# A change to a kernel

A Trainium2 kernel in Tile for eight cores. Each change is traced through the code before it is run; then its result is given, and at the end why.

## The inputs

From the reference program:

~~~python
D_MODEL = 2048
BATCH = 1
SEQ = 256
DEPTH = 1
HEAD_DIM = 128
SB_HEADS = 6
SB_BLOCK = 128
DIL_GROUPS = ((128, 1), (512, 4), (2048, 16))
DIL_HEADS_PER_GROUP = 2
DIL_HEADS = DIL_HEADS_PER_GROUP * len(DIL_GROUPS)
GLA_HEADS = 4
GLA_DK = 128
GLA_DV = 256
GLA_GATE_RANK = 16
GLA_GATE_TAU = 16.0
GLA_CHUNK = 64
N_BRANCH = 3
D_FF = -(-8 * D_MODEL // (3 * 256)) * 256
N_MOD = 6
EPS = 1e-6
SB_W = SB_HEADS * HEAD_DIM
DIL_W = DIL_HEADS * HEAD_DIM
DIL_OUT_W = DIL_HEADS_PER_GROUP * HEAD_DIM
GLA_QK_W = GLA_HEADS * GLA_DK
GLA_V_W = GLA_HEADS * GLA_DV
IN_SPLITS = (SB_W, SB_W, SB_W, DIL_W, DIL_W, DIL_W, GLA_QK_W, GLA_QK_W, GLA_V_W, GLA_V_W, GLA_GATE_RANK, N_BRANCH * D_MODEL)
IN_WIDTH = sum(IN_SPLITS)
kernel_name = "hybrid_sb_dilated_gla_adaln_block"
_drawn_inputs = setup_float32
def setup_float32(seed: int = 0) -> dict:
    key = jax.random.key(0)
    ks = jax.random.split(key, 20)
    L, D = DEPTH, D_MODEL
    def normal(k, shape, scale):
        return jax.random.normal(k, shape, jnp.float32) * scale
    return {
        "x": normal(ks[0], (BATCH, SEQ, D), 1.0),
        "c": normal(ks[1], (BATCH, D), 1.0),
        "w_ada": normal(ks[2], (L, D, N_MOD * D), 0.5 * D ** -0.5),
        "b_ada": normal(ks[3], (L, N_MOD * D), 0.02),
        "norm1_gain": 1.0 + normal(ks[4], (L, D), 0.02),
        "norm2_gain": 1.0 + normal(ks[5], (L, D), 0.02),
        "w_in": normal(ks[6], (L, D, IN_WIDTH), D ** -0.5),
        "sb_q_gain": 1.0 + normal(ks[7], (L, HEAD_DIM), 0.02),
        "sb_k_gain": 1.0 + normal(ks[8], (L, HEAD_DIM), 0.02),
        "dil_q_gain": 1.0 + normal(ks[9], (L, HEAD_DIM), 0.02),
        "dil_k_gain": 1.0 + normal(ks[10], (L, HEAD_DIM), 0.02),
        "w_gla_a": normal(ks[11], (L, GLA_GATE_RANK, GLA_QK_W), GLA_GATE_RANK ** -0.5),
        "b_gla_a": normal(ks[12], (L, GLA_QK_W), 0.02),
        "gla_out_gain": 1.0 + normal(ks[13], (L, GLA_DV), 0.02),
        "w_br_sb": normal(ks[14], (L, SB_W, D), SB_W ** -0.5),
        "w_br_dil": normal(ks[15], (L, DIL_OUT_W, D), DIL_OUT_W ** -0.5),
        "w_br_gla": normal(ks[16], (L, GLA_V_W, D), GLA_V_W ** -0.5),
        "w_out": normal(ks[17], (L, D, D), D ** -0.5),
        "w_ffn_in": normal(ks[18], (L, D, 2 * D_FF), D ** -0.5),
        "w_ffn_out": normal(ks[19], (L, D_FF, D), D_FF ** -0.5),
    }
def setup_float32(seed=0):
    import zlib
    import numpy as np
    out = dict(_drawn_inputs(seed))
    spreads = {}
    factors = {'norm1_gain': 8.0,
     'norm2_gain': 8.0,
     'sb_q_gain': 28.673,
     'sb_k_gain': 30.827,
     'dil_q_gain': 8.0,
     'dil_k_gain': 8.0,
     'w_gla_a': 2.965,
     'b_gla_a': 41.957,
     'gla_out_gain': 8.0}
    for name, (base, spread) in spreads.items():
        noise = np.random.default_rng([zlib.crc32(name.encode()), seed]).standard_normal(out[name].shape)
        drawn = base * np.exp(spread * noise) if base else spread * noise
        out[name] = __import__('jax').numpy.asarray(drawn.astype(out[name].dtype))
    for name, factor in factors.items():
        out[name] = (out[name] * factor).astype(out[name].dtype)
    return out
def setup_inputs():
    return {k: jnp.asarray(v).astype(jnp.bfloat16) for k, v in setup_float32(0).items()}
~~~

## The kernel

This version passes the check below. Parts that the changes do not touch are left out, as marked.

~~~python
from contextlib import ExitStack
import concourse.bass as bass
from concourse import mybir
C8 = ("core_a", "core_b", "hbm")
AF = mybir.ActivationFunctionType
ALU = mybir.AluOpType
AX = mybir.AxisListType
bf = mybir.dt.bfloat16
f32 = mybir.dt.float32
i32 = mybir.dt.int32
EPS = 1e-6
G = [list(range(8))]
DF = 5632
DFC = 704
GATE0 = 7696
def input_shard_spec():
    return {
        "w_br_sb": (None, None, C8),
        "w_br_dil": (None, None, C8),
        "w_br_gla": (None, None, C8),
        "w_out": (None, None, C8),
        "w_ffn_out": (None, C8, None),
        "norm2_gain": (None, C8),
    }
def kernel(tc, ins, outs):
    nc = tc.nc
    out = outs[0]
    V, S, P, T, SP = nc.vector, nc.scalar, nc.gpsimd, nc.tensor, nc.sync
    x = ins["x"][0]
    w_ada = ins["w_ada"][0]
    w_in = ins["w_in"][0]
    w_fi = ins["w_ffn_in"][0]
    w_fo = ins["w_ffn_out"][0]
    with tc.sbuf_pool(name="w", bufs=1) as wp, tc.sbuf_pool(name="s", bufs=1) as sp, \
            tc.psum_pool(name="ps", bufs=4) as pp, ExitStack() as es:
        es.enter_context(tc.manual_schedule(engines={mybir.EngineType.SP}))
        pps = [None]
        cnt = [0]
        def ps():
            cnt[0] += 1
            if pps[0] is not None and cnt[0] % 2:
                return pps[0].tile([128, 512], f32, name="pb")
            return pp.tile([128, 512], f32, name="ps")
        cur = [sp]
        tps = []
        class _TP:
            def tile(self, *a, **k):
                return tps[-1].tile(*a, **k)
        tp = _TP()
        pre = ExitStack()
        xpool = pre.enter_context(tc.sbuf_pool(name="xpre", bufs=1))
        def st(shape, name, dt=f32):
            return cur[-1].tile(shape, dt, name=name)
        ada_t = [wp.tile([128, 16, 256], bf, name=f"ada{i}") for i in range(4)]
        AW = wp.tile([128, 16, 1152], bf, name="AW")
        GW = wp.tile([128, 3, 16, 256], bf, name="GW")
        BR = wp.tile([128, 16, 256], bf, name="BR")
        WO = wp.tile([128, 16, 256], bf, name="WO")
        FI = wp.tile([128, 16, 1408], bf, name="FI")
        hist = []
        depth = [0]
        def ld(o, i):
            d = SP.dma_start(out=o, in_=i)
            hist.append(d.ins)
            if depth[0] and len(hist) > depth[0]:
                tc.add_manual_dep(d.ins, hist[-1 - depth[0]].name,
                                  mybir.DependencyInfo(mybir.DependencyClass.Sync, mybir.DependencyReason.DATA))
        def kp(ap):
            return ap.rearrange("(k p) n -> p k n", p=128)
        apos = [0]
        def al(shape, dt=f32):
            n = 1
            for d in shape[1:]:
                n *= d
            w = n * (2 if dt == f32 else 1)
            v = FI[:].rearrange("p k n -> p (k n)")[:, 18432 - apos[0] - w:18432 - apos[0]]
            apos[0] += w
            if dt == f32:
                v = v.bitcast(f32)
            if len(shape) == 3:
                v = v.rearrange("p (a b) -> p a b", a=shape[1])
            return v
        cw = xpool.tile([16, 128], bf, name="cw")
        n1w = xpool.tile([16, 128], bf, name="n1w")
        ba = xpool.tile([6, 256], bf, name="ba")
        gw = xpool.tile([5, 128], bf, name="gw")
        ng = xpool.tile([2, 256], bf, name="ng")
        x32 = xpool.tile([128, 512], bf, name="x32")
        xn = FI[:].rearrange("p k n -> p (k n)")[:, 18432:22528].rearrange("p (b d) -> p b d", b=2)
        xs = st([128, 2, 256], "xs", bf)
        wga_b = st([16, 128], "wga_b", bf)
        S.dma_start(out=cw[:], in_=ins["c"].rearrange("o (k p) -> (o k) p", p=128))
        S.dma_start(out=n1w[:], in_=ins["norm1_gain"].rearrange("o (k p) -> (o k) p", p=128))
        def ldx(e, q):
            e.dma_start(out=xn[:, :, q * 512:(q + 1) * 512],
                        in_=x[:, q * 512:(q + 1) * 512].rearrange("(b p) d -> p b d", p=128))
        ldx(S, 0)
        S.preload_act_table_set("natural_log_exp_and_others")
        pid = SP.partition_id()
        def load_ada(t, j, parts=2):
            src = kp(w_ada[:, bass.ds(pid * 256 + j * 2048, 256)])
            n = 16 // parts
            for i in range(parts):
                ld(t[:, i * n:(i + 1) * n, :], src[:, i * n:(i + 1) * n, :])
        SP.dma_start(out=x32[:], in_=x[bass.ds(pid * 32, 32), :].rearrange("t (q f) -> (t q) f", q=4))
        load_ada(ada_t[0], 1)
        SP.dma_start(out=ba[:], in_=ins["b_ada"].rearrange("o (j n) -> (o j) n", j=6)[:, bass.ds(pid * 256, 256)])
        load_ada(ada_t[1], 0)
        pid = nc.partition_id()
        hd = pid % 4
        for i, nm in enumerate(("sb_q_gain", "sb_k_gain", "dil_q_gain", "dil_k_gain")):
            P.dma_start(out=gw[i:i + 1, :], in_=ins[nm][:, :])
        P.dma_start(out=ng[0:1, :], in_=ins["norm2_gain"][:, :])
        P.dma_start(out=ng[1:2, :], in_=ins["gla_out_gain"][:, :])
        P.dma_start(out=gw[4:5, :], in_=ins["b_gla_a"][:, bass.ds(hd * 128, 128)])
        P.dma_start(out=wga_b[:], in_=ins["w_gla_a"][0][:, bass.ds(hd * 128, 128)])
        P.dma_start(out=xs[:], in_=x[:, bass.ds(pid * 256, 256)].rearrange("(b p) d -> p b d", p=128))
        ones_f = st([128, 256], "ones_f")
        V.memset(ones_f[:], 1.0)
        ones_b = st([128, 128], "ones_b", bf)
        V.memset(ones_b[:], 1.0)
        eps_t = st([128, 1], "eps_t")
        V.memset(eps_t[:], EPS)
        id_f = st([128, 128], "id_f")
        P.affine_select(out=id_f[:], in_=ones_f[:, 0:128], pattern=[[-1, 128]], compare_op=ALU.is_equal,
# ... lines 126 to 128 left out
        sel = st([128, 32], "sel")
        P.affine_select(out=sel[:], in_=ones_f[:, 0:32], pattern=[[-4, 32]], compare_op=ALU.is_ge,
                        fill=0.0, base=0, channel_multiplier=1)
        P.affine_select(out=sel[:], in_=sel[:], pattern=[[4, 32]], compare_op=ALU.is_ge,
                        fill=0.0, base=3, channel_multiplier=-1)
# ... lines 134 to 136 left out
        def ptb():
            return ps()[:].bitcast(bf)
# ... lines 139 to 148 left out
        pv = ptb()
# ... lines 150 to 152 left out
        vT = st([128, 28], "vT")
        V.tensor_copy(vT[:], pv[:, 0:28])
        baT = vT[:, 16:28].rearrange("p (m j) -> p j m", m=2)
        def ada_mm(t):
            p = ps()
            for m in range(2):
                for k in range(16):
                    T.matmul(p[:, m:m + 1], lhsT=t[:, k, m * 128:(m + 1) * 128], rhs=sc[:, k:k + 1],
                             start=k == 0, stop=k == 15)
            return p
        def bada(j):
            return baT[:, j, :]
        def allgather(dst, src):
            with tc.collective(replica_groups=G, shared_outs=[dst], sems=1) as cc:
                (recv,) = cc.sems
                pat = "R p f -> S p R f"
                inc = cc.remote_dma_broadcast_einops(dst, src, remote_sem=recv, repeat=pat)
                cc.wait_inc(recv, inc, acquire=[dst])
        def alltoall(dst, src):
            with tc.collective(replica_groups=G, shared_outs=[dst], sems=1) as cc:
                (recv,) = cc.sems
                inc = cc.remote_dma_broadcast_einops(dst, src, remote_sem=recv, rearrange="R p S f -> S p R f")
                cc.wait_inc(recv, inc, acquire=[dst])
        m_ss = st([128, 1], "m_ss")
        e_ss = st([128, 8, 1], "e_ss")
        junk = xpool.tile([128, 512], bf, name="junk")
        S.activation(junk[:], x32[:], AF.Square, accum_out=m_ss[:])
        allgather(e_ss[:], m_ss[:])
        m_ada = st([128, 4], "m_ada")
        e_ada = st([128, 8, 4], "e_ada")
        pj = ada_mm(ada_t[0])
        V.tensor_tensor(m_ada[:, 2:4], pj[:, 0:2], bada(1), op=ALU.add)
        pj = ada_mm(ada_t[1])
        V.tensor_tensor(m_ada[:, 0:2], pj[:, 0:2], bada(0), op=ALU.add)
        V.tensor_copy(xn[:, 0, 512:514], m_ada[:, 0:2])
        allgather(e_ada[:], m_ada[:])
        smat = xpool.tile([128, 8, 32], f32, name="smat")
        V.tensor_tensor(smat[:], sel[:].unsqueeze(1).to_broadcast([128, 8, 32]),
                        e_ss[:].to_broadcast([128, 8, 32]), op=ALU.mult)
        smf = smat[:].rearrange("p r t -> p (r t)")
        pS = ps()
        T.matmul(pS[:, 0:256], lhsT=ones_f[:, 0:128], rhs=smf, start=True, stop=True)
        for tb in range(2):
            T.matmul(pS[:, 256 + tb:257 + tb], lhsT=smf[:, tb * 128:(tb + 1) * 128], rhs=ones_f[:, 0:1],
                     start=True, stop=True)
        L1 = st([128, 258], "L1")
        S.activation(L1[:], pS[:, 0:258], AF.Ln, scale=1.0 / 2048, bias=eps_t[:])
        invr = xpool.tile([128, 256], f32, name="invr")
        S.activation(invr[:], L1[:, 0:256], AF.Exp, scale=0.5)
        rstd = st([128, 258], "rstd")
        S.activation(rstd[:], L1[:], AF.Exp, scale=-0.5)
        nrstd = st([128, 256], "nrstd")
        V.tensor_scalar_mul(nrstd[:], rstd[:, 0:256], -1.0)
        erow = st([128, 256], "erow", bf)
        V.scalar_tensor_tensor(erow[:], invr[:], EPS, invr[:], op0=ALU.mult, op1=ALU.mult)
        pv = ps()
        gTw = st([5, 128], "gTw")
        V.tensor_copy(gTw[:], gw[:])
        ngw = st([2, 256], "ngw")
        V.tensor_copy(ngw[:], ng[:])
        T.transpose(pv[:, 0:5], gTw[:], id_f[0:5, 0:5])
        for m in range(2):
            T.transpose(pv[:, 6 + 2 * m:8 + 2 * m], ngw[:, m * 128:(m + 1) * 128], id_f[0:2, 0:2])
        gT = st([128, 5], "gT")
        V.tensor_copy(gT[:], pv[:, 0:5])
        nT = st([128, 2, 2], "nT")
        V.tensor_copy(nT[:], pv[:, 6:10].rearrange("p (m w) -> p w m", m=2))
        a1 = st([128, 16], "a1")
        V.scalar_tensor_tensor(a1[:].rearrange("p (r m) -> p r m", r=8), e_ada[:, :, 2:4], 1.0,
                               vT[:, 0:16].rearrange("p (r m) -> p r m", r=8), op0=ALU.add, op1=ALU.mult)
        sh1 = st([128, 16], "sh1")
        V.tensor_copy(sh1[:].rearrange("p (r m) -> p r m", r=8), e_ada[:, :, 0:2])
        h = st([128, 16, 256], "h", bf)
        pxs = [None] * 4
        def xtrans(q):
            for kk in range(4):
                k = q * 4 + kk
                for tb in range(2):
                    T.transpose(pxs[q][:, kk * 256 + tb * 128:kk * 256 + (tb + 1) * 128],
                                xn[:, tb, k * 128:(k + 1) * 128], id_b[:])
        def make_h(q):
            for kk in range(4):
                k = q * 4 + kk
                t = tp.tile([128, 256], f32, name="ht")
                S.activation(t[:], invr[:], AF.Copy, scale=sh1[:, k:k + 1])
                V.scalar_tensor_tensor(h[:, k, :], pxs[q][:, kk * 256:(kk + 1) * 256], a1[:, k:k + 1], t[:],
                                       op0=ALU.mult, op1=ALU.add)
        sg = st([128, 3, 2, 256], "sg")
        def load_gates():
            for b in range(3):
                src = kp(w_in[:, bass.ds(pid * 256 + GATE0 + b * 2048, 256)])
                for i in range(2):
                    SP.dma_start(out=GW[:, b, i * 8:(i + 1) * 8, :], in_=src[:, i * 8:(i + 1) * 8, :])
        def gate(b, m):
            p = ps()
            for k in range(16):
                T.matmul(p[:, 0:256], lhsT=GW[:, b, k, m * 128:(m + 1) * 128], rhs=h[:, k, :], start=k == 0, stop=k == 15)
            g = tp.tile([128, 256], f32, name="gt")
            V.tensor_tensor(g[:], p[:, 0:256], nrstd[:], op=ALU.mult)
            V.tensor_scalar_min(g[:], g[:], 43.0)
            S.activation(g[:], g[:], AF.Exp)
            S.activation(g[:], g[:], AF.Ln, bias=1.0)
            S.activation(sg[:, b, m, :], g[:], AF.Exp, scale=-1.0)
        def wave(cols, first=False):
            if first:
                xe = ExitStack()
                xtp = xe.enter_context(tc.psum_pool(name="xt", bufs=4))
                for q in range(4):
                    pxs[q] = xtp.tile([128, 1024], bf, name="xt")
                xtrans(0)
                xtrans(1)
            pl = [pp.tile([128, 512], f32, name="ps") for _ in cols]
            for k in range(16):
                if first and k % 4 == 0:
                    make_h(k // 4)
                    if 0 < k < 12:
                        xtrans(k // 4 + 1)
                for p, (lo, w) in zip(pl, cols):
                    T.matmul(p[0:w, 0:256], lhsT=AW[:, k, lo:lo + w], rhs=h[:, k, :], start=k == 0, stop=k == 15)
            if first:
                xe.close()
            return pl
        def vnat(lo, w, dst):
            for tb in range(2):
                p = ps()
                for k in range(16):
                    T.matmul(p[:, 0:w], lhsT=h[:, k, tb * 128:(tb + 1) * 128], rhs=AW[:, k, lo:lo + w],
                             start=k == 0, stop=k == 15)
                S.activation(dst[:, tb, :], p[:, 0:w], AF.Copy, scale=rstd[:, 256 + tb:257 + tb])
        def load_cols(pieces, cuts, wx=False):
            for n, (lo, hi) in enumerate(zip(cuts[:-1], cuts[1:])):
                for dlo, src in pieces:
                    SP.dma_start(out=AW[:, lo:hi, dlo:dlo + src.shape[1]], in_=kp(src)[:, lo:hi, :])
                if wx and n < 3:
                    ldx(SP, n + 1)
        def qk_ss(p):
            sq = tp.tile([128, 256], bf, name="sq")
            S.activation(sq[:], p[:, 0:256], AF.Square)
            p2 = ps2()
            T.matmul(p2[:, 0:256], lhsT=ones_b[:], rhs=sq[:], start=True, stop=False)
            T.matmul(p2[:, 0:256], lhsT=ones_b[:], rhs=erow[:], start=False, stop=True)
            return p2
        def qk_fin(p, p2, gain, qh):
            r = tp.tile([128, 256], f32, name="qkr")
            S.activation(r[:], p2[:, 0:256], AF.Ln, scale=1.0 / 128)
            S.activation(r[:], r[:], AF.Exp, scale=-0.5)
            V.scalar_tensor_tensor(qh, p[:, 0:256], gain, r[:], op0=ALU.mult, op1=ALU.mult)
        def ps2():
            return pps[0].tile([128, 512], f32, name="pb")
        def common_qkv(gcol):
            gq = st([128, 2], "gq")
            V.tensor_scalar_mul(gq[:, 0:1], gT[:, gcol:gcol + 1], 128.0 ** -0.5)
            V.tensor_copy(gq[:, 1:2], gT[:, gcol + 1:gcol + 2])
            qk = al([128, 6, 256])
            pl = wave([(i * 128, 128) for i in range(4)], first=True)
            open_ps(arm_pb)
            vv = st([128, 2, 384], "vv", bf)
            p45 = []
            for i in range(4, 6):
                p = ps2()
                for k in range(16):
                    T.matmul(p[:, 0:256], lhsT=AW[:, k, i * 128:(i + 1) * 128], rhs=h[:, k, :], start=k == 0, stop=k == 15)
                p45.append(p)
                for n in (2 * i - 8, 2 * i - 7):
                    p2 = qk_ss(pl[n])
                    qk_fin(pl[n], p2, gq[:, 1:2] if n >= 3 else gq[:, 0:1], qk[:, n, :])
            pv_ = []
            for tb in range(2):
                p = pp.tile([128, 512], f32, name="ps")
                for k in range(16):
                    T.matmul(p[:, 0:384], lhsT=h[:, k, tb * 128:(tb + 1) * 128], rhs=AW[:, k, 768:1152],
                             start=k == 0, stop=k == 15)
                p2 = qk_ss(p45[tb])
                qk_fin(p45[tb], p2, gq[:, 1:2], qk[:, 4 + tb, :])
                S.activation(vv[:, tb, :], p[:, 0:384], AF.Copy, scale=rstd[:, 256 + tb:257 + tb])
            return qk, vv
        def arm_sb():
            i = pid % 2
            def c(base, lo, n):
                return w_in[:, bass.ds(i * 384 + (base + lo), n)]
            CU = (0, 2, 6, 10, 16)
# ... lines 334 to 344 left out
            U = st([128, 128], "U", bf)
# ... lines 346 to 349 left out
            def f_z(hh):
# ... lines 351 to 354 left out
                az = tp.tile([128, 384], f32, name="az")
# ... lines 356 to 358 left out
                sps = tp.tile([128, 384], f32, name="sps")
                V.scalar_tensor_tensor(sps[:], z[:, 0:384], 0.0, az[:], op0=ALU.max, op1=ALU.add)
                lr = tp.tile([128, 384], bf, name="lr")
                V.tensor_tensor(lr[:], sps[:], nm[:].rearrange("p a b -> p (a b)"), op=ALU.mult)
                lb = tp.tile([128, 384], f32, name="lb")
                V.tensor_tensor(lb[:], z[:, 0:384], sps[:], op=ALU.subtract)
                st8[hh] = [lr, lb]
            def f_a(hh):
# ... lines 367 to 373 left out
                w = tp.tile([128, 384], bf, name="wsb")
# ... lines 375 to 378 left out
            def f_o(hh):
                w = st8[hh]
                o = ps()
                vs = [vv[:, tb, hh * 128:(hh + 1) * 128] for tb in range(2)]
                T.matmul(o[:, 0:128], lhsT=vs[0], rhs=w[:, 0:128], start=True, stop=True)
                T.matmul(o[:, 128:256], lhsT=vs[0], rhs=w[:, 128:256], start=True, stop=False)
                T.matmul(o[:, 128:256], lhsT=vs[1], rhs=w[:, 256:384], start=False, stop=True)
                V.tensor_copy(mo[0][:, hh, :], o[:, 0:128])
                V.tensor_copy(mo[1][:, hh, :], o[:, 128:256])
# ... lines 388 to 399 left out
        def arm_dil(j):
            def c(base, g):
                return w_in[:, base + (2 * g + j) * 128:base + (2 * g + j) * 128 + 128]
# ... lines 403 to 424 left out
            PT = st([128, 3, 384], "PT", bf)
            prs = []
            for tb in range(2):
                W = 128 + 128 * tb
# ... lines 429 to 463 left out
        def arm_gla():
            def c(base, n):
                return w_in[:, bass.ds(hd * n + base, n)]
# ... lines 467 to 470 left out
            LV = (64, 32, 16, 8)
# ... lines 472 to 499 left out
            R = rstd[:, 0:256]
# ... lines 501 to 532 left out
            D = tp.tile([128, 256], f32, name="Dl")
            V.tensor_scalar(D[:], cum[:], cum[:, 127:128], None, op0=ALU.subtract)
            E = D
# ... lines 536 to 545 left out
            D0 = tp.tile([128, 256], f32, name="Dl")
# ... lines 547 to 562 left out
            for b in LV:
                n = 128 // b
                cv = cum[:].rearrange("p (n b) -> p n b", b=2 * b)
                Dl = tp.tile([128, 256], f32, name="Dl")
# ... lines 567 to 570 left out
                def hv(t, o):
                    return t[:].rearrange("p (n b) -> p n b", b=2 * b)[:, :, o:o + b]
# ... lines 573 to 578 left out
                tl = tp.tile([128, 2, 128], bf, name="tl")
# ... lines 580 to 597 left out
            for m in range(2):
                V.tensor_tensor(rs[:, m, :], rs[:, m, :], ro[:], op=ALU.mult)
                for hf in range(2):
                    V.scalar_tensor_tensor(mo[hf][:, m, :], o[:, m * 256 + hf * 128:m * 256 + hf * 128 + 128],
                                           nT[:, 1, m:m + 1], rs[:, m, hf * 128:(hf + 1) * 128],
                                           op0=ALU.mult, op1=ALU.mult)
        arm_pb = [None]
        def open_ps(a_):
            pps[0] = a_[0].enter_context(tc.psum_pool(name="pb", bufs=4))
        role = pid // 4 + pid // 6 + pid // 7
        snap = (tps[:], cur[:])
        for arm in tc.Switch(role, 4, hint="role"):
            with tc.sbuf_pool(name=f"arm{arm}", bufs=1) as ap_, \
                    tc.sbuf_pool(name=f"tarm{arm}", bufs=2) as at_, ExitStack() as ae:
                cur.append(ap_)
                tps.append(at_)
                arm_pb[0] = ae
                pps[0] = None
# ... lines 616 to 627 left out
        for i in range(2):
            ld(BR[:, i * 3:i * 3 + 3, :], kp(ins["w_br_sb"][0])[:, i * 3:i * 3 + 3, :])
        ld(BR[:, 6:8, :], kp(ins["w_br_dil"][0]))
        for i in range(2):
            ld(BR[:, 8 + i * 4:12 + i * 4, :], kp(ins["w_br_gla"][0])[:, i * 4:i * 4 + 4, :])
        load_ada(ada_t[2], 2, 4)
        for i in range(4):
            ld(WO[:, i * 4:(i + 1) * 4, :], kp(ins["w_out"][0])[:, i * 4:(i + 1) * 4, :])
        load_ada(ada_t[3], 4, 4)
        load_ada(ada_t[0], 3, 4)
        gsrc = kp(w_fi[:, bass.ds(pid * DFC, DFC)])
        usrc = kp(w_fi[:, bass.ds(pid * DFC + DF, DFC)])
        for i in range(8):
            ks_ = slice(i * 2, i * 2 + 2)
            ld(FI[:, ks_, 0:640], gsrc[:, ks_, 0:640])
            ld(FI[:, ks_, 640:1280], usrc[:, ks_, 0:640])
        ld(FI[:, :, 1280:1344], gsrc[:, :, 640:704])
        ld(FI[:, :, 1344:1408], usrc[:, :, 640:704])
        load_ada(ada_t[1], 5, 4)
        FO = AW[:].rearrange("p k n -> p (k n)")[:, 0:12288].rearrange("p (c n) -> p c n", c=6)
        P.memset(FO[64:128, 5, :], 0.0)
        for c in range(5):
            ld(FO[:, c, :], w_fo[c * 128:(c + 1) * 128, :])
        ld(FO[0:64, 5, :], w_fo[640:704, :])
        post = es.enter_context(tc.sbuf_pool(name="post", bufs=1))
        cur.append(post)
        tps.append(es.enter_context(tc.sbuf_pool(name="tpost", bufs=2)))
        pps[0] = es.enter_context(tc.psum_pool(name="pbx", bufs=4))
        AWf = AW[:].rearrange("p k n -> p (k n)")
        GWf = GW[:].rearrange("p b k n -> p (b k n)")
        def gv(i):
            return GWf[:, i * 2048:(i + 1) * 2048].rearrange("p (r f) -> p r f", r=8)
# ... lines 660 to 663 left out
        ex = [t[:].rearrange("p k n -> p (k n)")[:, 0:2112].rearrange("p (r a t) -> p r a t", r=8, a=2)
              for t in (BR, ada_t[2])]
        my = [st([128, 2, 128], f"my{hf}", bf) for hf in range(2)]
        mx1 = [st([128, 2, 132], f"mx{hf}", bf) for hf in range(2)]
        x1 = st([128, 2, 256], "x1")
        for hf in range(2):
            P.memset(mx1[hf][:], 0.0)
        def fl(t):
            return t[:].rearrange("p a b -> p (a b)")
        def fl4(t):
            return t[:].rearrange("p r a b -> p r (a b)")
        for hf in range(2):
            allgather(eo[hf].rearrange("p r a t -> p r (a t)"), fl(mo[hf]))
        gate(1, 1)
        gate(2, 0)
        gate(2, 1)
        px = ps()[:].bitcast(bf)
        for m in range(2):
            for tb in range(2):
                T.transpose(px[:, m * 256 + tb * 128:m * 256 + (tb + 1) * 128], xs[:, tb, m * 128:(m + 1) * 128], id_b[:])
        xT = st([128, 2, 256], "xT", bf)
        V.tensor_copy(xT[:], px[:, 0:512].rearrange("p (m t) -> p m t", m=2))
        g1 = st([128, 2], "g1")
        pj = ada_mm(ada_t[2])
        V.tensor_tensor(g1[:], pj[:, 0:2], bada(2), op=ALU.add)
        for hf in range(2):
            tsl = slice(hf * 128, hf * 128 + 128)
            prod = []
            for b in range(3):
                p = ps()
# ... lines 694 to 703 left out
                t = tp.tile([128, 2, 128], f32, name=f"yb{b}")
                V.tensor_tensor(t[:], p[:, 0:256].rearrange("p (m t) -> p m t", m=2), sg[:, b, :, tsl], op=ALU.mult)
                prod.append(t)
            V.tensor_tensor(prod[0][:], prod[0][:], prod[1][:], op=ALU.add)
            V.tensor_tensor(my[hf][:], prod[0][:], prod[2][:], op=ALU.add)
            allgather(ey[hf].rearrange("p r a t -> p r (a t)"), fl(my[hf]))
        s2 = st([128, 2], "s2")
        pj = ada_mm(ada_t[3])
        V.tensor_tensor(s2[:], pj[:, 0:2], bada(4), op=ALU.add)
        a2 = st([128, 2], "a2")
        V.scalar_tensor_tensor(a2[:], s2[:], 1.0, nT[:, 0, :], op0=ALU.add, op1=ALU.mult)
        pj = ada_mm(ada_t[0])
        for hf in range(2):
            V.tensor_tensor(mx1[hf][:, :, 128:129].rearrange("p m o -> p (m o)"), pj[:, 0:2], bada(3), op=ALU.add)
        for hf in range(2):
# ... lines 719 to 724 left out
            sqx = tp.tile([128, 2, 128], bf, name="sqx")
            for m in range(2):
                V.scalar_tensor_tensor(x1[:, m, tsl], p[:, m * 128:(m + 1) * 128], g1[:, m:m + 1], xT[:, m, tsl],
                                       op0=ALU.mult, op1=ALU.add)
                S.activation(mx1[hf][:, m, 0:128], x1[:, m, tsl], AF.Copy, scale=a2[:, m:m + 1])
            S.activation(sqx[:], x1[:, :, tsl], AF.Square)
            p2 = ps()
            for m in range(2):
                T.matmul(p2[:, 0:1], lhsT=sqx[:, m, :], rhs=ones_b[:, 0:1], start=m == 0, stop=m == 1)
            V.tensor_copy(mx1[hf][:, 0, 130:131], p2[:, 0:1])
            V.tensor_tensor(mx1[hf][:, 0, 131:132], p2[:, 0:1], mx1[hf][:, 0, 130:131], op=ALU.subtract)
            allgather(ex[hf].rearrange("p r a t -> p r (a t)"), fl(mx1[hf]))
        pj = ada_mm(ada_t[1])
        g2 = st([128, 2], "g2")
        V.tensor_tensor(g2[:], pj[:, 0:2], bada(5), op=ALU.add)
        g2d = st([128, 256], "g2d")
        for m in range(2):
            V.tensor_scalar_mul(g2d[:, m * 128:(m + 1) * 128], id_f[:], g2[:, m:m + 1])
        pg = ps()
        T.matmul(pg[:, 0:256], lhsT=ones_f[:, 0:128], rhs=g2d[:], start=True, stop=True)
# ... lines 745 to 747 left out
        for hf in range(2):
# ... lines 749 to 752 left out
        bsb = st([128, 11], "bsb")
# ... lines 754 to 758 left out
        ub = st([128, 1], "ub")
        for hf in range(2):
            P.memset(act[hf][:], 0.0)
        for hf in range(2):
            e = ex[hf]
            tot = st([128, 1], f"tot{hf}")
            V.reduce_sum(tot[:], e[:, :, 0, 130:132], axis=AX.XY)
            dg = tp.tile([128, 128], f32, name="dg")
            V.tensor_scalar_mul(dg[:], id_f[:], tot[:])
            p = ps()
            T.matmul(p[:, 0:128], lhsT=ones_f[:, 0:128], rhs=dg[:], start=True, stop=True)
            r2 = st([128, 128], f"r2{hf}")
            S.activation(r2[:], p[:, 0:128], AF.Ln, scale=1.0 / 2048, bias=eps_t[:])
            S.activation(r2[:], r2[:], AF.Exp, scale=-0.5)
            N = 129 if hf == 0 else 128
            def blk(ci):
                p = ps()
                for k in range(16):
                    T.matmul(p[:, 0:N], lhsT=FI[:, k, ci * 128:(ci + 1) * 128], rhs=e[:, k // 2, k % 2, 0:N],
                             start=k == 0, stop=k == 15)
                if hf == 0:
                    V.tensor_copy(bsb[:, ci:ci + 1], p[:, 128:129])
                t = tp.tile([128, 128], f32, name="ft")
                V.tensor_tensor(t[:], p[:, 0:128], r2[:], op=ALU.mult)
                return t
            for ci in range(5):
                tg = blk(ci)
                tu = blk(5 + ci)
                S.activation(tg[:], tg[:], AF.Silu, bias=bsb[:, ci:ci + 1])
                V.scalar_tensor_tensor(act[hf][:, ci, :], tu[:], bsb[:, 5 + ci:6 + ci], tg[:], op0=ALU.add, op1=ALU.mult)
            tt = blk(10)
            if hf == 0:
                V.tensor_copy(ub[0:64, :], bsb[64:128, 10:11])
            tu = tp.tile([64, 128], f32, name="ftu")
            V.tensor_copy(tu[:], tt[64:128, :])
            S.activation(tt[0:64, :], tt[0:64, :], AF.Silu, bias=bsb[0:64, 10:11])
            V.scalar_tensor_tensor(act[hf][0:64, 5, :], tu[:], ub[0:64, :], tt[0:64, :], op0=ALU.add, op1=ALU.mult)
            for n in range(4):
                p = ps()
                for c in range(6):
                    T.matmul(p[:, 0:512], lhsT=act[hf][:, c, :], rhs=FO[:, c, n * 512:(n + 1) * 512],
                             start=c == 0, stop=c == 5)
                dst = mp[hf][:, 2 * n:2 * n + 2, :].rearrange("p a b -> p (a b)")
                if n % 2 == 0:
                    V.tensor_copy(dst, p[:, 0:512])
# ... lines 804 to 806 left out
        for hf in range(2):
# ... lines 808 to 810 left out
            t = tp.tile([128, 256], f32, name="fin")
# ... lines 812 to 816 left out
~~~

## The check

Each version is built for the chip and then run in the instruction-level simulator with its race detector on. The run must end, and the outputs must be finite and agree with the reference within bounds. A version can fail by a data race, a semaphore race, a deadlock, NaN or inf, wrong values, a read of memory that it has not written, or a refusal by the build. The simulator fills memory that was never written with NaN and refuses most reads of bytes that still belong to an earlier tile. Tile gives a tile its slot at its first write; tiles of one tag take their slots in the order in which the code first writes them, while other ready work may be reordered; a deadlock over slots is found when the kernel is built. The race detector takes semaphore waits and drains, with what follows from them, as order. Queue order serves between TensorE's matmuls and transposes, except in the row-tile case below; on another engine it does not order a compute instruction's write after an earlier compute instruction's read, whatever the distance. It also counts as data races, when nothing orders them, two engines on one PSUM bank and 32-partition quadrant, reads included; two matmuls from different row tiles of one tiling mode into one bank and quadrant; and two Pool instructions in which different Q7 cores both read or both write the same 16 partitions, the cores being counted from each operand's start partition. A wait on an engine's compute instruction covers its earlier compute instructions. Most reads of SBUF or PSUM bytes last written under another tensor's name are refused, padding included.

## Change 1, to the kernel above

~~~diff
--- before.py
+++ after.py
@@ -33,7 +33,7 @@
     w_fo = ins["w_ffn_out"][0]
     with tc.sbuf_pool(name="w", bufs=1) as wp, tc.sbuf_pool(name="s", bufs=1) as sp, \
             tc.psum_pool(name="ps", bufs=4) as pp, ExitStack() as es:
-        es.enter_context(tc.manual_schedule(engines={mybir.EngineType.SP}))
+        es.enter_context(tc.manual_schedule(engines={mybir.EngineType.SP, mybir.EngineType.PE}))
         pps = [None]
         cnt = [0]
         def ps():
@@ -59,8 +59,11 @@
         FI = wp.tile([128, 16, 1408], bf, name="FI")
         hist = []
         depth = [0]
-        def ld(o, i):
+        def ld(o, i, after=None):
             d = SP.dma_start(out=o, in_=i)
+            if after is not None:
+                tc.add_manual_dep(d.ins, after.ins.name,
+                                  mybir.DependencyInfo(mybir.DependencyClass.Sync, mybir.DependencyReason.DATA))
             hist.append(d.ins)
             if depth[0] and len(hist) > depth[0]:
                 tc.add_manual_dep(d.ins, hist[-1 - depth[0]].name,
@@ -97,24 +100,28 @@
         ldx(S, 0)
         S.preload_act_table_set("natural_log_exp_and_others")
         pid = SP.partition_id()
-        def load_ada(t, j, parts=2):
+        def load_ada(t, j, parts=2, after=None):
             src = kp(w_ada[:, bass.ds(pid * 256 + j * 2048, 256)])
             n = 16 // parts
             for i in range(parts):
-                ld(t[:, i * n:(i + 1) * n, :], src[:, i * n:(i + 1) * n, :])
+                ld(t[:, i * n:(i + 1) * n, :], src[:, i * n:(i + 1) * n, :], after)
         SP.dma_start(out=x32[:], in_=x[bass.ds(pid * 32, 32), :].rearrange("t (q f) -> (t q) f", q=4))
         load_ada(ada_t[0], 1)
         SP.dma_start(out=ba[:], in_=ins["b_ada"].rearrange("o (j n) -> (o j) n", j=6)[:, bass.ds(pid * 256, 256)])
         load_ada(ada_t[1], 0)
         pid = nc.partition_id()
         hd = pid % 4
-        for i, nm in enumerate(("sb_q_gain", "sb_k_gain", "dil_q_gain", "dil_k_gain")):
-            P.dma_start(out=gw[i:i + 1, :], in_=ins[nm][:, :])
-        P.dma_start(out=ng[0:1, :], in_=ins["norm2_gain"][:, :])
-        P.dma_start(out=ng[1:2, :], in_=ins["gla_out_gain"][:, :])
-        P.dma_start(out=gw[4:5, :], in_=ins["b_gla_a"][:, bass.ds(hd * 128, 128)])
-        P.dma_start(out=wga_b[:], in_=ins["w_gla_a"][0][:, bass.ds(hd * 128, 128)])
-        P.dma_start(out=xs[:], in_=x[:, bass.ds(pid * 256, 256)].rearrange("(b p) d -> p b d", p=128))
+        role = pid // 4 + pid // 6 + pid // 7
+        ET = mybir.EngineType
+        tc.switch_hint({e: role for e in (ET.PE, ET.Activation, ET.DVE, ET.Pool, ET.SP)}, 4, "role")
+        def late_loads():
+            for i, nm in enumerate(("sb_q_gain", "sb_k_gain", "dil_q_gain", "dil_k_gain")):
+                SP.dma_start(out=gw[i:i + 1, :], in_=ins[nm][:, :])
+            SP.dma_start(out=ng[0:1, :], in_=ins["norm2_gain"][:, :])
+            SP.dma_start(out=ng[1:2, :], in_=ins["gla_out_gain"][:, :])
+            SP.dma_start(out=gw[4:5, :], in_=ins["b_gla_a"][:, bass.ds(hd * 128, 128)])
+            SP.dma_start(out=wga_b[:], in_=ins["w_gla_a"][0][:, bass.ds(hd * 128, 128)])
+            SP.dma_start(out=xs[:], in_=x[:, bass.ds(pid * 256, 256)].rearrange("(b p) d -> p b d", p=128))
         ones_f = st([128, 256], "ones_f")
         V.memset(ones_f[:], 1.0)
         ones_b = st([128, 128], "ones_b", bf)
@@ -162,14 +169,17 @@
             return p
         def bada(j):
             return baT[:, j, :]
+        nstr = [0]
         def allgather(dst, src):
-            with tc.collective(replica_groups=G, shared_outs=[dst], sems=1) as cc:
+            nstr[0] += 1
+            with tc.collective(replica_groups=G, shared_outs=[dst], sems=1, stream=f"x{nstr[0]}") as cc:
                 (recv,) = cc.sems
                 pat = "R p f -> S p R f"
                 inc = cc.remote_dma_broadcast_einops(dst, src, remote_sem=recv, repeat=pat)
                 cc.wait_inc(recv, inc, acquire=[dst])
         def alltoall(dst, src):
-            with tc.collective(replica_groups=G, shared_outs=[dst], sems=1) as cc:
+            nstr[0] += 1
+            with tc.collective(replica_groups=G, shared_outs=[dst], sems=1, stream=f"x{nstr[0]}") as cc:
                 (recv,) = cc.sems
                 inc = cc.remote_dma_broadcast_einops(dst, src, remote_sem=recv, rearrange="R p S f -> S p R f")
                 cc.wait_inc(recv, inc, acquire=[dst])
@@ -187,41 +197,42 @@
         V.tensor_copy(xn[:, 0, 512:514], m_ada[:, 0:2])
         allgather(e_ada[:], m_ada[:])
         smat = xpool.tile([128, 8, 32], f32, name="smat")
-        V.tensor_tensor(smat[:], sel[:].unsqueeze(1).to_broadcast([128, 8, 32]),
-                        e_ss[:].to_broadcast([128, 8, 32]), op=ALU.mult)
-        smf = smat[:].rearrange("p r t -> p (r t)")
-        pS = ps()
-        T.matmul(pS[:, 0:256], lhsT=ones_f[:, 0:128], rhs=smf, start=True, stop=True)
-        for tb in range(2):
-            T.matmul(pS[:, 256 + tb:257 + tb], lhsT=smf[:, tb * 128:(tb + 1) * 128], rhs=ones_f[:, 0:1],
-                     start=True, stop=True)
         L1 = st([128, 258], "L1")
-        S.activation(L1[:], pS[:, 0:258], AF.Ln, scale=1.0 / 2048, bias=eps_t[:])
         invr = xpool.tile([128, 256], f32, name="invr")
-        S.activation(invr[:], L1[:, 0:256], AF.Exp, scale=0.5)
         rstd = st([128, 258], "rstd")
-        S.activation(rstd[:], L1[:], AF.Exp, scale=-0.5)
         nrstd = st([128, 256], "nrstd")
-        V.tensor_scalar_mul(nrstd[:], rstd[:, 0:256], -1.0)
         erow = st([128, 256], "erow", bf)
-        V.scalar_tensor_tensor(erow[:], invr[:], EPS, invr[:], op0=ALU.mult, op1=ALU.mult)
-        pv = ps()
-        gTw = st([5, 128], "gTw")
-        V.tensor_copy(gTw[:], gw[:])
-        ngw = st([2, 256], "ngw")
-        V.tensor_copy(ngw[:], ng[:])
-        T.transpose(pv[:, 0:5], gTw[:], id_f[0:5, 0:5])
-        for m in range(2):
-            T.transpose(pv[:, 6 + 2 * m:8 + 2 * m], ngw[:, m * 128:(m + 1) * 128], id_f[0:2, 0:2])
         gT = st([128, 5], "gT")
-        V.tensor_copy(gT[:], pv[:, 0:5])
         nT = st([128, 2, 2], "nT")
-        V.tensor_copy(nT[:], pv[:, 6:10].rearrange("p (m w) -> p w m", m=2))
         a1 = st([128, 16], "a1")
-        V.scalar_tensor_tensor(a1[:].rearrange("p (r m) -> p r m", r=8), e_ada[:, :, 2:4], 1.0,
-                               vT[:, 0:16].rearrange("p (r m) -> p r m", r=8), op0=ALU.add, op1=ALU.mult)
         sh1 = st([128, 16], "sh1")
-        V.tensor_copy(sh1[:].rearrange("p (r m) -> p r m", r=8), e_ada[:, :, 0:2])
+        def front():
+            V.tensor_tensor(smat[:], sel[:].unsqueeze(1).to_broadcast([128, 8, 32]),
+                            e_ss[:].to_broadcast([128, 8, 32]), op=ALU.mult)
+            smf = smat[:].rearrange("p r t -> p (r t)")
+            pS = ps()
+            T.matmul(pS[:, 0:256], lhsT=ones_f[:, 0:128], rhs=smf, start=True, stop=True)
+            for tb in range(2):
+                T.matmul(pS[:, 256 + tb:257 + tb], lhsT=smf[:, tb * 128:(tb + 1) * 128], rhs=ones_f[:, 0:1],
+                         start=True, stop=True)
+            S.activation(L1[:], pS[:, 0:258], AF.Ln, scale=1.0 / 2048, bias=eps_t[:])
+            S.activation(invr[:], L1[:, 0:256], AF.Exp, scale=0.5)
+            S.activation(rstd[:], L1[:], AF.Exp, scale=-0.5)
+            V.tensor_scalar_mul(nrstd[:], rstd[:, 0:256], -1.0)
+            V.scalar_tensor_tensor(erow[:], invr[:], EPS, invr[:], op0=ALU.mult, op1=ALU.mult)
+            V.scalar_tensor_tensor(a1[:].rearrange("p (r m) -> p r m", r=8), e_ada[:, :, 2:4], 1.0,
+                                   vT[:, 0:16].rearrange("p (r m) -> p r m", r=8), op0=ALU.add, op1=ALU.mult)
+            V.tensor_copy(sh1[:].rearrange("p (r m) -> p r m", r=8), e_ada[:, :, 0:2])
+        def late_vecs(pv):
+            gTw = tp.tile([5, 128], f32, name="gTw")
+            V.tensor_copy(gTw[:], gw[:])
+            ngw = tp.tile([2, 256], f32, name="ngw")
+            V.tensor_copy(ngw[:], ng[:])
+            T.transpose(pv[:, 0:5], gTw[:], id_f[0:5, 0:5])
+            for m in range(2):
+                T.transpose(pv[:, 6 + 2 * m:8 + 2 * m], ngw[:, m * 128:(m + 1) * 128], id_f[0:2, 0:2])
+            V.tensor_copy(gT[:], pv[:, 0:5])
+            V.tensor_copy(nT[:], pv[:, 6:10].rearrange("p (m w) -> p w m", m=2))
         h = st([128, 16, 256], "h", bf)
         pxs = [None] * 4
         def xtrans(q):
@@ -248,11 +259,12 @@
             for k in range(16):
                 T.matmul(p[:, 0:256], lhsT=GW[:, b, k, m * 128:(m + 1) * 128], rhs=h[:, k, :], start=k == 0, stop=k == 15)
             g = tp.tile([128, 256], f32, name="gt")
-            V.tensor_tensor(g[:], p[:, 0:256], nrstd[:], op=ALU.mult)
+            gi = V.tensor_tensor(g[:], p[:, 0:256], nrstd[:], op=ALU.mult)
             V.tensor_scalar_min(g[:], g[:], 43.0)
             S.activation(g[:], g[:], AF.Exp)
             S.activation(g[:], g[:], AF.Ln, bias=1.0)
             S.activation(sg[:, b, m, :], g[:], AF.Exp, scale=-1.0)
+            return gi
         def wave(cols, first=False):
             if first:
                 xe = ExitStack()
@@ -260,16 +272,17 @@
                 for q in range(4):
                     pxs[q] = xtp.tile([128, 1024], bf, name="xt")
                 xtrans(0)
-                xtrans(1)
+                front()
+                make_h(0)
             pl = [pp.tile([128, 512], f32, name="ps") for _ in cols]
             for k in range(16):
-                if first and k % 4 == 0:
-                    make_h(k // 4)
-                    if 0 < k < 12:
-                        xtrans(k // 4 + 1)
+                if first and k % 4 == 2 and k < 12:
+                    xtrans(k // 4 + 1)
+                    make_h(k // 4 + 1)
                 for p, (lo, w) in zip(pl, cols):
                     T.matmul(p[0:w, 0:256], lhsT=AW[:, k, lo:lo + w], rhs=h[:, k, :], start=k == 0, stop=k == 15)
             if first:
+                late_vecs(xtp.tile([128, 1024], bf, name="xt")[:].bitcast(f32))
                 xe.close()
             return pl
         def vnat(lo, w, dst):
@@ -285,6 +298,8 @@
                     SP.dma_start(out=AW[:, lo:hi, dlo:dlo + src.shape[1]], in_=kp(src)[:, lo:hi, :])
                 if wx and n < 3:
                     ldx(SP, n + 1)
+            if wx:
+                late_loads()
         def qk_ss(p):
             sq = tp.tile([128, 256], bf, name="sq")
             S.activation(sq[:], p[:, 0:256], AF.Square)
@@ -300,11 +315,11 @@
         def ps2():
             return pps[0].tile([128, 512], f32, name="pb")
         def common_qkv(gcol):
+            qk = al([128, 6, 256])
+            pl = wave([(i * 128, 128) for i in range(4)], first=True)
             gq = st([128, 2], "gq")
             V.tensor_scalar_mul(gq[:, 0:1], gT[:, gcol:gcol + 1], 128.0 ** -0.5)
             V.tensor_copy(gq[:, 1:2], gT[:, gcol + 1:gcol + 2])
-            qk = al([128, 6, 256])
-            pl = wave([(i * 128, 128) for i in range(4)], first=True)
             open_ps(arm_pb)
             vv = st([128, 2, 384], "vv", bf)
             p45 = []
@@ -604,8 +619,6 @@
         arm_pb = [None]
         def open_ps(a_):
             pps[0] = a_[0].enter_context(tc.psum_pool(name="pb", bufs=4))
-        role = pid // 4 + pid // 6 + pid // 7
-        snap = (tps[:], cur[:])
         for arm in tc.Switch(role, 4, hint="role"):
             with tc.sbuf_pool(name=f"arm{arm}", bufs=1) as ap_, \
                     tc.sbuf_pool(name=f"tarm{arm}", bufs=2) as at_, ExitStack() as ae:
@@ -633,22 +646,29 @@
         load_ada(ada_t[2], 2, 4)
         for i in range(4):
             ld(WO[:, i * 4:(i + 1) * 4, :], kp(ins["w_out"][0])[:, i * 4:(i + 1) * 4, :])
-        load_ada(ada_t[3], 4, 4)
-        load_ada(ada_t[0], 3, 4)
         gsrc = kp(w_fi[:, bass.ds(pid * DFC, DFC)])
         usrc = kp(w_fi[:, bass.ds(pid * DFC + DF, DFC)])
-        for i in range(8):
-            ks_ = slice(i * 2, i * 2 + 2)
-            ld(FI[:, ks_, 0:640], gsrc[:, ks_, 0:640])
-            ld(FI[:, ks_, 640:1280], usrc[:, ks_, 0:640])
-        ld(FI[:, :, 1280:1344], gsrc[:, :, 640:704])
-        ld(FI[:, :, 1344:1408], usrc[:, :, 640:704])
-        load_ada(ada_t[1], 5, 4)
         FO = AW[:].rearrange("p k n -> p (k n)")[:, 0:12288].rearrange("p (c n) -> p c n", c=6)
-        P.memset(FO[64:128, 5, :], 0.0)
-        for c in range(5):
-            ld(FO[:, c, :], w_fo[c * 128:(c + 1) * 128, :])
-        ld(FO[0:64, 5, :], w_fo[640:704, :])
+        def load_fi(c, after):
+            lo, w, g0, u0 = ((0, 256, 0, 512), (256, 256, 256, 768), (512, 192, 1024, 1216))[c]
+            for src, o in ((gsrc, g0), (usrc, u0)):
+                for i in range(4):
+                    ks_ = slice(i * 4, i * 4 + 4)
+                    ld(FI[:, ks_, o:o + w], src[:, ks_, lo:lo + w], after)
+        def load_fo():
+            for c in range(5):
+                ld(FO[:, c, :], w_fo[c * 128:(c + 1) * 128, :])
+            ld(FO[0:64, 5, :], w_fo[640:704, :])
+        def fi_blk(k, ci):
+            if ci < 4:
+                return FI[:, k, ci * 128:ci * 128 + 128]
+            if ci == 4:
+                return FI[:, k, 1024:1152]
+            if ci < 9:
+                return FI[:, k, 512 + (ci - 5) * 128:512 + (ci - 4) * 128]
+            if ci == 9:
+                return FI[:, k, 1216:1344]
+            return FI[:, k, 1024:1408].rearrange("p (a n) -> p a n", a=2)[:, :, 128:192]
         post = es.enter_context(tc.sbuf_pool(name="post", bufs=1))
         cur.append(post)
         tps.append(es.enter_context(tc.sbuf_pool(name="tpost", bufs=2)))
@@ -674,7 +694,10 @@
             return t[:].rearrange("p r a b -> p r (a b)")
         for hf in range(2):
             allgather(eo[hf].rearrange("p r a t -> p r (a t)"), fl(mo[hf]))
-        gate(1, 1)
+        P.memset(FO[64:128, 5, :], 0.0)
+        gi = gate(1, 1)
+        load_ada(ada_t[3], 4, 4, gi)
+        load_ada(ada_t[0], 3, 4, gi)
         gate(2, 0)
         gate(2, 1)
         px = ps()[:].bitcast(bf)
@@ -683,9 +706,6 @@
                 T.transpose(px[:, m * 256 + tb * 128:m * 256 + (tb + 1) * 128], xs[:, tb, m * 128:(m + 1) * 128], id_b[:])
         xT = st([128, 2, 256], "xT", bf)
         V.tensor_copy(xT[:], px[:, 0:512].rearrange("p (m t) -> p m t", m=2))
-        g1 = st([128, 2], "g1")
-        pj = ada_mm(ada_t[2])
-        V.tensor_tensor(g1[:], pj[:, 0:2], bada(2), op=ALU.add)
         for hf in range(2):
             tsl = slice(hf * 128, hf * 128 + 128)
             prod = []
@@ -705,8 +725,13 @@
                 V.tensor_tensor(t[:], p[:, 0:256].rearrange("p (m t) -> p m t", m=2), sg[:, b, :, tsl], op=ALU.mult)
                 prod.append(t)
             V.tensor_tensor(prod[0][:], prod[0][:], prod[1][:], op=ALU.add)
-            V.tensor_tensor(my[hf][:], prod[0][:], prod[2][:], op=ALU.add)
+            yi = V.tensor_tensor(my[hf][:], prod[0][:], prod[2][:], op=ALU.add)
             allgather(ey[hf].rearrange("p r a t -> p r (a t)"), fl(my[hf]))
+            if hf == 0:
+                load_fi(0, yi)
+        g1 = st([128, 2], "g1")
+        pj = ada_mm(ada_t[2])
+        V.tensor_tensor(g1[:], pj[:, 0:2], bada(2), op=ALU.add)
         s2 = st([128, 2], "s2")
         pj = ada_mm(ada_t[3])
         V.tensor_tensor(s2[:], pj[:, 0:2], bada(4), op=ALU.add)
@@ -732,8 +757,13 @@
             for m in range(2):
                 T.matmul(p2[:, 0:1], lhsT=sqx[:, m, :], rhs=ones_b[:, 0:1], start=m == 0, stop=m == 1)
             V.tensor_copy(mx1[hf][:, 0, 130:131], p2[:, 0:1])
-            V.tensor_tensor(mx1[hf][:, 0, 131:132], p2[:, 0:1], mx1[hf][:, 0, 130:131], op=ALU.subtract)
+            xi = V.tensor_tensor(mx1[hf][:, 0, 131:132], p2[:, 0:1], mx1[hf][:, 0, 130:131], op=ALU.subtract)
             allgather(ex[hf].rearrange("p r a t -> p r (a t)"), fl(mx1[hf]))
+            if hf == 0:
+                load_fi(1, xi)
+                load_fi(2, xi)
+                load_ada(ada_t[1], 5, 4, xi)
+                load_fo()
         pj = ada_mm(ada_t[1])
         g2 = st([128, 2], "g2")
         V.tensor_tensor(g2[:], pj[:, 0:2], bada(5), op=ALU.add)
@@ -759,40 +789,56 @@
         ub = st([128, 1], "ub")
         for hf in range(2):
             P.memset(act[hf][:], 0.0)
-        for hf in range(2):
-            e = ex[hf]
+        r2 = [st([128, 128], f"r2{hf}") for hf in range(2)]
+        def stats2(hf):
             tot = st([128, 1], f"tot{hf}")
-            V.reduce_sum(tot[:], e[:, :, 0, 130:132], axis=AX.XY)
+            V.reduce_sum(tot[:], ex[hf][:, :, 0, 130:132], axis=AX.XY)
             dg = tp.tile([128, 128], f32, name="dg")
             V.tensor_scalar_mul(dg[:], id_f[:], tot[:])
             p = ps()
             T.matmul(p[:, 0:128], lhsT=ones_f[:, 0:128], rhs=dg[:], start=True, stop=True)
-            r2 = st([128, 128], f"r2{hf}")
-            S.activation(r2[:], p[:, 0:128], AF.Ln, scale=1.0 / 2048, bias=eps_t[:])
-            S.activation(r2[:], r2[:], AF.Exp, scale=-0.5)
+            S.activation(r2[hf][:], p[:, 0:128], AF.Ln, scale=1.0 / 2048, bias=eps_t[:])
+            S.activation(r2[hf][:], r2[hf][:], AF.Exp, scale=-0.5)
+        def blk_mm(hf, ci):
+            p = ps()
             N = 129 if hf == 0 else 128
-            def blk(ci):
-                p = ps()
-                for k in range(16):
-                    T.matmul(p[:, 0:N], lhsT=FI[:, k, ci * 128:(ci + 1) * 128], rhs=e[:, k // 2, k % 2, 0:N],
-                             start=k == 0, stop=k == 15)
-                if hf == 0:
-                    V.tensor_copy(bsb[:, ci:ci + 1], p[:, 128:129])
-                t = tp.tile([128, 128], f32, name="ft")
-                V.tensor_tensor(t[:], p[:, 0:128], r2[:], op=ALU.mult)
-                return t
-            for ci in range(5):
-                tg = blk(ci)
-                tu = blk(5 + ci)
+            for k in range(16):
+                T.matmul(p[:, 0:N], lhsT=fi_blk(k, ci), rhs=ex[hf][:, k // 2, k % 2, 0:N], start=k == 0, stop=k == 15)
+            return p
+        def blk_ev(hf, ci, p):
+            if hf == 0:
+                V.tensor_copy(bsb[:, ci:ci + 1], p[:, 128:129])
+            t = tp.tile([128, 128], f32, name="ft")
+            V.tensor_tensor(t[:], p[:, 0:128], r2[hf][:], op=ALU.mult)
+            return t
+        def ffn_group(hf, cis, first=False):
+            for ci in cis:
+                pg_ = blk_mm(hf, ci)
+                pu_ = blk_mm(hf, 5 + ci)
+                if first:
+                    stats2(hf)
+                    first = False
+                tg = blk_ev(hf, ci, pg_)
+                tu = blk_ev(hf, 5 + ci, pu_)
                 S.activation(tg[:], tg[:], AF.Silu, bias=bsb[:, ci:ci + 1])
                 V.scalar_tensor_tensor(act[hf][:, ci, :], tu[:], bsb[:, 5 + ci:6 + ci], tg[:], op0=ALU.add, op1=ALU.mult)
-            tt = blk(10)
+        def ffn_tail(hf):
+            tt = blk_ev(hf, 10, blk_mm(hf, 10))
             if hf == 0:
                 V.tensor_copy(ub[0:64, :], bsb[64:128, 10:11])
             tu = tp.tile([64, 128], f32, name="ftu")
             V.tensor_copy(tu[:], tt[64:128, :])
             S.activation(tt[0:64, :], tt[0:64, :], AF.Silu, bias=bsb[0:64, 10:11])
             V.scalar_tensor_tensor(act[hf][0:64, 5, :], tu[:], ub[0:64, :], tt[0:64, :], op0=ALU.add, op1=ALU.mult)
+        ffn_group(0, (0, 1), True)
+        ffn_group(1, (0, 1), True)
+        ffn_group(0, (2, 3))
+        ffn_group(1, (2, 3))
+        ffn_group(0, (4,))
+        ffn_tail(0)
+        ffn_group(1, (4,))
+        ffn_tail(1)
+        for hf in range(2):
             for n in range(4):
                 p = ps()
                 for c in range(6):
~~~

### Trace

1. Hunks, in diff order.
- `manual_schedule` gains PE, so PE keeps code order.
- `ld` and `load_ada` gain `after`, a Sync edge.
- The small loads move from Pool to SP in `late_loads` (gw, ng, wga_b, xs). `role` moves up, and `switch_hint` is added.
- Collectives get one stream each.
- The statistics go into `front()`, the gain vectors into `late_vecs(pv)`. Tags gTw and ngw move to `tp`.
- `gate` returns its first V instruction.
- `wave` has a new order and a fifth "xt" tile.
- `load_cols` calls `late_loads`.
- `gq` is moved after the wave, and `snap` is removed.
- FI gets a new column layout, `load_fi`, `load_fo` and `fi_blk`.
- The FO memset, several loads and `ada_mm(ada_t[2])` move later.
- The FFN is split into groups with PSUM tiles pg_, pu_ and stats p.

2. Does each h block exist before its matmul? Before the loop come `xtrans(0)`, `front()` and `make_h(0)`, giving h[0..3]. The test `k % 4 == 2 and k < 12` fires at k=2, 6 and 10, making h[4..7], h[8..11] and h[12..15]. These are first read at k=4, 8 and 12. At k=14 nothing fires, and none is due. All 16 blocks are written in time.

3. Do the PSUM slots suffice with PE in code order? `pps[0] = None` precedes each arm, so `pS` comes from `pp` (four banks), and `xt` takes the other four. `pl` then needs four `pp` slots. The fourth waits for `pS`, which is released by `S.activation(L1[:], pS[:, 0:258]...)`. That activation needs only the three matmuls already ahead on PE. There is no cycle. The L1 read covers columns 0:256, 256 and 257, all of them written.

4. The fifth "xt" tile, with bufs=4, takes a slot freed when a `make_h` has read its pxs. The first such reads depend on `xtrans(0)`, `front` and the e_ada gather, all earlier on PE or before the Switch. The bitcast gives [128,512] f32. The transposes write 0:5, 6:8 and 8:10, and the copies read 0:5 and 6:10, so column 5 is never read. Both V reads are traced after all the transposes into that bank, and Tile serializes a same-bank pair of two engines within a tensor. Both operand shapes start at partition 0, so they share a row position. This closes.

5. Who writes gw and ng before `late_vecs`? `late_loads` runs when `wx` is true. The same flag issues `ldx(SP, 1..3)`, the only printed loads of xn columns 512 and up, which `xtrans(1..3)` need in every arm. The calls themselves are in lines left out. gw gets rows 0 to 3 and 4, and ng gets rows 0 and 1, so the full-tile copies read nothing unwritten. SP performs plain loads, legal on HWDGE, and `pid`, `hd` were made by `nc.partition_id()` for all engines. Does the pool still stand? `make_h` read invr from `xpool` inside the arm already, so `xpool` is likely open during the wave.

6. `gT` is now written at the end of the wave. `gq` reads it after `wave(...)`, so the printed use is ordered. `arm_gla` may read gT or wga_b in its left-out lines; that cannot be settled here. nT, rstd, nrstd and erow live in `sp` and are written by every arm that calls the first wave. Post-Switch readers (`a2`, `gate`) follow. Whether `snap` is used in lines 616 to 627 is also unseen.

7. PE order in `common_qkv`: pb holds p45[0], two p2, p45[1], two p2, then two more p2. Each p2 is freed by `qk_fin`, whose Ln needs only its own two matmuls, already issued. Live at most: two p45 and two p2, four banks. The `pv_` tiles reuse `pp` slots after the pl reads. No later PE instruction is needed to free a slot. arm_sb, arm_dil and arm_gla are partly left out, so their PE order stays open.

8. SP is also in code order. Can an `after` edge close a cycle? ada_t[3] and ada_t[0] wait on `gi`, which needs gate(1,1): GW and h, loaded in the arm. `load_fi(0, yi)` waits on my[0], which needs BR and the eo gather; the BR loads are ahead. The `xi` edges need WO and g1 from ada_t[2], and through PE's code order the matmuls on ada_t[3] and ada_t[0]: all earlier on SP. `ada_mm(ada_t[1])` sits after both hf trips on PE, so xi of hf 0 does not wait for it. No cycle.

9. Buffer reuse: ex[1] lies in ada_t[2] and ex[0] in BR. The moved `ada_mm(ada_t[2])` is traced after the ey loop but before `allgather(ex[hf]...)`, so its reads precede the acquire of that output. ada_t[0] and ada_t[1] are reloaded after their first `ada_mm`, and Tile tracks that WAR.

10. FO: the memset covers rows 64:128 of c=5, the last load rows 0:64, and c=0..4 are loaded whole. Twelve thousand two hundred eighty-eight columns hold 6 × 2048. All are written before the final matmuls.

11. FI layout. Chunk 0: gate 0:256 at 0, up at 512. Chunk 1: gate 256:512 at 256, up at 768. Chunk 2: gate 512:704 at 1024:1216, up at 1216:1408. `fi_blk`: ci=3 reads 384:512, ci=5 reads 512:640, ci=8 reads 896:1024, ci=4 reads 1024:1152, ci=9 reads 1216:1344. For ci=10, `a=2` has stride 192 and 128:192 gives 1152:1216 and 1344:1408, which are gate 640:704 and up 640:704, in the order the tail expects. This stationary operand is [128,2,64], 128 columns with partitions in dim 0, which the Trainium skill allows as later element steps. It does not say how a weight load with two runs is handled; the build could object, though no stated rule forbids it.

12. FFN slots: pg_ and pu_ go to alternate pools by `cnt` parity, then stats takes a third tile. `blk_ev` needs r2, which needs the stats matmul, only two tiles after pg_, with four slots per pool. Tag "ft" has two slots: tg and tu, freed by the act write. Order of bias: bsb columns 0, 1, 5, 6 are written by group (0,(0,1)) before hf 1 reads them; the same holds for 2, 3, 4, and for column 10 and ub through `ffn_tail(0)`. `r2[hf]` is written by `stats2(hf)` in each first group. The 129-column read is kept for hf 0.

13. Streams: each collective takes its `recv` semaphore from `cc.sems` and waits on its own `inc`, with `acquire=[dst]`. Destinations in flight together, e_ss with e_ada or the hf pairs, are separate by name or by base tile where printed. Builder limits on stream names are unseen.

14. Space: `sp` loses gTw and ngw (512 and 1024 bytes), and the arm pool gains two slots of each, a net of about 1.5 KiB in the arms. The total cannot be formed.

15. Weighing: no printed step yields a fault. The riskiest new access is the fifth xt tile read through f32, closed by the make_h reads that free its slot and by the two copies that follow all three transposes. Residual risk is PE code order in the partly hidden arms (deadlock), an early hidden read of gT, and a build refusal of the two-run weight operand. The forecast is a pass.

Verdict before the run: it passes the check (chance of passing: 75 in 100).

### Result

The version was refused by the build.

~~~text
AssertionError: matmul: the stationary operand (lhsT) lowers to [[22528, 128], [192, 2], [1, 64]], which must be a [K, M] pattern with exactly one free dimension (got 3 dims including the partition dim); slice or rearrange lhsT so its free dims merge (the compiler back end: "RHS AP can only have one free dimension")
~~~

## Trying a fix

The message refuses an `lhsT` with two free dimensions. 22528 is FI's row of 16 × 1408 elements and 128 its partitions; `[192, 2], [1, 64]` is what `fi_blk` returns for ci=10: two runs of 64 columns, 1152:1216 and 1344:1408, starting 192 apart. They cannot merge. The change's last `return` in `fi_blk` sets it off, because chunk 2 puts gate 512:704 at 1024 and up 512:704 at 1216, so up 512:640 separates the two tails. Step 11 saw the two runs but let them pass. A repair must make both tails adjacent, gate first, while blocks 4 and 9 stay contiguous. Placing up 640:704 at 1216 and up 512:640 at 1280 does this within the late loads. The other printed `lhsT` slices have one free dimension.

~~~diff
--- before.py
+++ after.py
@@ -651,6 +651,8 @@
         FO = AW[:].rearrange("p k n -> p (k n)")[:, 0:12288].rearrange("p (c n) -> p c n", c=6)
         def load_fi(c, after):
-            lo, w, g0, u0 = ((0, 256, 0, 512), (256, 256, 256, 768), (512, 192, 1024, 1216))[c]
-            for src, o in ((gsrc, g0), (usrc, u0)):
+            pieces = (((gsrc, 0, 256, 0), (usrc, 0, 256, 512)),
+                      ((gsrc, 256, 256, 256), (usrc, 256, 256, 768)),
+                      ((gsrc, 512, 192, 1024), (usrc, 640, 64, 1216), (usrc, 512, 128, 1280)))[c]
+            for src, lo, w, o in pieces:
                 for i in range(4):
                     ks_ = slice(i * 4, i * 4 + 4)
@@ -668,6 +670,6 @@
                 return FI[:, k, 512 + (ci - 5) * 128:512 + (ci - 4) * 128]
             if ci == 9:
-                return FI[:, k, 1216:1344]
-            return FI[:, k, 1024:1408].rearrange("p (a n) -> p a n", a=2)[:, :, 128:192]
+                return FI[:, k, 1280:1408]
+            return FI[:, k, 1152:1280]
         post = es.enter_context(tc.sbuf_pool(name="post", bufs=1))
         cur.append(post)
~~~

Block 4 reads 1024:1152, block 10 reads 1152:1280 with gate before up, and block 9 reads 1280:1408. Each has one free dimension, and the three cover chunk 2 exactly. Four more SP loads carry the same `xi` edge, and no space is added. All arms were already traced when the build stopped, but slot allocation, PE code order in the partly hidden arms and the simulator run came later and could still expose a hidden fault. A pass is likelier than not. Chance of passing: 70 in 100.

The patched version passed the check.

The run confirms that block 10 as one run, 1152:1280, is accepted, and the outputs agree; the patched version was not run on a chip. The patch cures the fault and keeps the whole change, at four more loads in chunk 2. "A repair must make both tails adjacent" is too strong: two 64-column matmuls, into partitions 0:64 and 64:128, would also give one-run operands, though no run tested them. No other printed place needs mending.

## Why change 1 failed

The rule that decides the case comes from the message: a stationary operand has exactly one free dimension. Where the inner step is 1, as here, two free dims of more than one element merge only where the outer step equals the length of the inner run, and in this slice it did not. Before the change, gate 640:704 was loaded at 1280 and up 640:704 at 1344, so the old `blk` took block 10 as one run, 1280:1408, like the other blocks.

On a chip. The build refuses this version, so no program exists and nothing reaches a chip.

The trace in hindsight. Step 11 reached the exact operand, "[128,2,64], 128 columns with partitions in dim 0", and noted that the build could object. Before that it leaned on the Trainium skill's rule that later dims are element steps along the partition. That rule settles which partitions an operand uses, not how many free dims a stationary operand may have. The step closed on "no stated rule forbids it", so the absence of a rule became a pass, and step 15 ranked the refusal only as residual risk. Its "no printed step yields a fault" is false: the printed last `return` of `fi_blk` is the fault.

The printed code gave the warning. The new slice was the only printed stationary operand with two runs; the other printed `lhsT` slices leave a single one.

Step 15 also named the fifth "xt" tile as the riskiest new access. The patched version keeps that tile and passed, as it keeps the PE code order and the late loads, so the residual risks of deadlock and of an early read of `gT` did not come true in the check.

Step 13 is loose in saying that a collective waits on its own `inc`: `cc.wait_inc`, as called here, declares the count, and this core's later reads and writes of `dst` wait for it. The refusal does not turn on this.

To carry over. When a weight buffer's layout changes, write each ordinary matmul's `lhsT` (FP8 DoubleRow, with its 3-D pattern, is apart) as [step, count] pairs and check that its free dims merge into one; a strided two-run slice is refused by the build, as this message states.
